# Macaron transformer block with stick-breaking attention between two feed-forward halves

A Trainium2 kernel in Tile, and a series of changes to it. Each change is traced through the code, then its result is given.

The kernel normalises rows, transposes them on the tensor engine and keeps each operand as a rounded part and a remainder (`xh`, `xl`), so that `mm3` forms a product from three matmuls. Both feed-forward halves use seven block products in place of eight: `ffn_in` stores its results to DRAM tiles, and `ffn_out` walks `SEVEN`, accumulates in the `ma` and `mb` PSUM banks and adds half of each result into `x_sb`. The attention phase sorts a plan of small steps, which project q, k and v per head pair, form sigmoid scores, scan them and apply the values. Order comes from tracked reads and writes of tiles, from slots that pass on only when every accessor of the old tile is done, and from `tc.issue_after` edges that queue one instruction behind another on the same engine.

## The inputs

The reference program's inputs, by name, type and shape:

~~~text
x: float32 [1, 1024, 1024]
l0_ff1_norm: float32 [1024]
l0_ff1_w_in: float32 [1024, 5632]
l0_ff1_w_out: float32 [2816, 1024]
l0_mix_norm: float32 [1024]
l0_sb_w_qkv: float32 [1024, 3072]
l0_sb_q_norm: float32 [64]
l0_sb_k_norm: float32 [64]
l0_sb_w_o: float32 [1024, 1024]
l0_ff2_norm: float32 [1024]
l0_ff2_w_in: float32 [1024, 5632]
l0_ff2_w_out: float32 [2816, 1024]
l1_ff1_norm: float32 [1024]
l1_ff1_w_in: float32 [1024, 5632]
l1_ff1_w_out: float32 [2816, 1024]
l1_mix_norm: float32 [1024]
l1_lru_w_in: float32 [1024, 2048]
l1_lru_conv_w: float32 [4, 1024]
l1_lru_conv_b: float32 [1024]
l1_lru_w_r: float32 [16, 64, 64]
l1_lru_b_r: float32 [1024]
l1_lru_w_i: float32 [16, 64, 64]
l1_lru_b_i: float32 [1024]
l1_lru_lambda: float32 [1024]
l1_lru_w_o: float32 [1024, 1024]
l1_ff2_norm: float32 [1024]
l1_ff2_w_in: float32 [1024, 5632]
l1_ff2_w_out: float32 [2816, 1024]
~~~

## The kernel

This version passes the check below.

~~~python
from contextlib import ExitStack, contextmanager, nullcontext
from functools import partial
import concourse.bass as bass
import concourse.tile as tile
from concourse import mybir
from concourse._compat import with_exitstack
from concourse.masks import make_identity
F32 = mybir.dt.float32
F32R = mybir.dt.float32r
I32 = mybir.dt.int32
AF = mybir.ActivationFunctionType
ALU = mybir.AluOpType
AX = mybir.AxisListType
PSUM = bass.MemoryType.PSUM
P = 128
T = 1024
D = 1024
F = 2816
H = 16
DH = 64
NT = T // P
KD = D // P
NJ = F // P
NP = H // 2
EPS = 1e-6
NHALF = 512
ORDER = (4, 5, 6, 7, 0, 1, 2, 3)
BANKS = {"bz": 3, "bq": 2, "bt": 2, "bo": 1, "ka": 2, "kc": 2, "kb": 4, "ma": 4, "mb": 4}
ON_POOL = {"wo0", "wo1", "wo2"}
PARTS = {"a": 10.0, "b": 14.0, "c": 21.0, "d": 16.0}
PAIR = sum(PARTS.values())
UNITS = {"a": (1, 1), "b": (0, 0), "c": (1, 0), "d": (0, 1)}
BEFORE = {"a": (0, 1), "b": (1, 1), "c": (0, 0), "d": (1, 0)}
FILLS = {"a": 4, "b": 6, "c": 8, "d": 6}
LOADS = (("c", 14.0), ("c", 15.0), ("d", 9.0), ("d", 10.0))
SHARES = (
    (("b", 6.0), 4, (0, 7)), (("b", 11.0), 5, (0, 7)), (("c", 3.0), 0, (0, 7)), (("c", 9.0), 1, (0, 7)),
    (("c", 15.0), 6, (0, 8)), (("d", 1.5), 2, (0, 7)), (("d", 5.0), 3, (0, 7)), (("d", 8.5), 4, (7, 8)),
    (("d", 12.5), 5, (7, 8)), (("d", 17.0), 7, (0, 8)),
)
TURN, APPLY = 4.0, 2.3
RAW = 6
RH = 4
H_TILES = 8
U_TILES = 18
PLACES = (9, 10, 11, 12, 8, 13, 14, 15, 4, 5, 6, 7, 3, 0, 2, 1)
IN_TURN = ("ka", "kc", "kb", "ma", "mb")
CHUNK = 256
NQ = NJ // 2
CHUNKS = ((0, 1), (2, 3), (4, 5), (6, 7), (8, 9), (10,))
SEVEN = (
    (5, "ma", True, (((0, 0), -1), ((0, 1), 1))),
    (1, "mb", True, (((0, 0), 1), ((1, 1), 1))),
    (4, "ma", True, (((1, 0), 1),)),
    (3, "mb", True, (((0, 1), 1), ((1, 1), 1))),
    (7, "ma", False, (((0, 0), 1),)),
    (2, "mb", True, (((1, 0), 1), ((1, 1), -1))),
    (6, "ma", True, (((1, 1), 1),)),
)
EARLY_CHUNKS = 3
BY_BLOCK = 3
SOON = 40
ON_POOL_H = {2: (1,), 6: (1, 3, 5)}
LATE = ((2, (0, 1)), (4, (2, 3)))
W_OF = {
    1: ((0, 0), (1, 1), "add"), 2: ((0, 0),), 3: ((0, 1), (1, 1), "subtract"), 4: ((1, 0), (0, 0), "subtract"),
    5: ((1, 1),), 6: ((0, 0), (0, 1), "add"), 7: ((1, 0), (1, 1), "add"),
}
H_OF = {
    1: ((0, 0), (1, 1), "add"), 2: ((0, 1), (1, 1), "add"), 3: ((0, 0),), 4: ((1, 1),), 5: ((0, 0), (1, 0), "add"),
    6: ((0, 1), (0, 0), "subtract"), 7: ((1, 0), (1, 1), "subtract"),
}
PROJECTION = ("wa", "wb", "wc", "wd", "x0", "we", "wf", "wg", "wh", "wi", "wj", "wk", "wl", "x1")
WO_FIRST = ("raw2", "raw3", "raw4", "raw5", "wa", "wd", "wb", "wc")
WO_SECOND = ("we", "wf", "wg", "wh", "wi", "wj", "wk", "wl")
EARLY = ("bq",)
ROUND = ("bq", "bt", "bq", "bt", "bo")
@with_exitstack
def macaron_kernel(ctx, tc, x, g1, w1_in, w1_out, gm, w_qkv, gq, gk, w_o, g2, w2_in, w2_out, out):
    nc = tc.nc
    act, dve, pool_e, pe, sp = nc.scalar, nc.vector, nc.gpsimd, nc.tensor, nc.sync
    cpool = ctx.enter_context(tc.tile_pool(name="cpool", bufs=1))
    dram = ctx.enter_context(tc.tile_pool(name="dram", bufs=1, space=bass.MemoryType.DRAM))
    turn = [0]
    place = {"u": 0, "rp": 0, "raw": 0, "rh": 0, "h": 0}
    def lane(name):
        return pool_e if name in ON_POOL else dve
    @contextmanager
    def pools(*names, side=None):
        with ExitStack() as s:
            yield {n: s.enter_context(tc.tile_pool(name=n, bufs=2, side=side, reuse_waits="tile")) for n in names}
    psum = []
    @contextmanager
    def banks(name):
        with tc.tile_pool(name=name, bufs=1, space=PSUM, reuse_waits="tile") as p:
            psum.append((p, {}))
            yield
            psum.pop()
    @contextmanager
    def as_at(mark):
        now = tc.cur_priority
        tc.cur_priority = mark
        yield
        tc.cur_priority = now
    @contextmanager
    def sooner(n):
        n = min(n, tc.cur_priority)
        tc.cur_priority -= n
        yield
        tc.cur_priority += n
    def bank(tag):
        p, used = psum[-1]
        if tag not in IN_TURN:
            return p.tile([P, NHALF], F32, name=tag, bufs=BANKS[tag])
        i = used[tag] = (used.get(tag, -1) + 1) % BANKS[tag]
        return p.tile([P, NHALF], F32, name=f"{tag}{i}", bufs=1)
    def lay_banks():
        p, _ = psum[-1]
        for tag, i in (("ma", 0), ("ma", 1), ("mb", 0), ("mb", 1), ("ma", 2), ("ma", 3), ("mb", 2), ("mb", 3)):
            p.tile([P, NHALF], F32, name=f"{tag}{i}", bufs=1)
    def any_bank(tags=ROUND):
        turn[0] += 1
        return bank(tags[turn[0] % len(tags)])
    below = cpool.tile([P, 16], F32, name="below")
    ident = cpool.tile([P, P], F32, name="ident")
    make_identity(nc, ident)
    xh = cpool.tile([P, KD, T], F32R, name="xh")
    xl = cpool.tile([P, KD, T], F32R, name="xl")
    above = cpool.tile([P, 104], F32, name="above")
    pool_e.memset(below, 0.0)
    pool_e.memset(above, 0.0)
    x_keep = [dram.tile([T, D], F32, name=f"x_keep{i}") for i in range(2)]
    o_keep = [dram.tile([NP * P, T], F32, name=f"o_keep{n}") for n in "hl"]
    def split(raw, hi, lo, engine=None):
        return (
            act.activation(hi, raw, AF.Copy).ins,
            (engine or dve).tensor_tensor(lo, raw, hi.bitcast(F32), op=ALU.subtract).ins,
        )
    def rsqrt(pool, ss, inv_n, y=None):
        shape = list(ss.shape)
        a, u = (pool.tile(shape, F32, name=f"rs_{n}", bufs=2 if y is None else 1) for n in "au")
        if y is None:
            y = pool.tile(shape, F32, name="rs_y")
            dve.tensor_scalar(a, ss, inv_n, EPS, op0=ALU.mult, op1=ALU.add)
        else:
            act.activation(a, ss, AF.Copy, scale=inv_n, bias=EPS)
        dve.tensor_scalar(y.bitcast(I32), a.bitcast(I32), -0.5, -550020641.0, op0=ALU.mult, op1=ALU.add)
        for _ in range(3):
            dve.scalar_tensor_tensor(out=u, in0=y, scalar=0.5, in1=a, op0=ALU.mult, op1=ALU.mult)
            dve.tensor_tensor(u, u, y, op=ALU.mult)
            dve.scalar_tensor_tensor(out=y, in0=u, scalar=1.5, in1=y, op0=ALU.subtract, op1=ALU.mult)
        return y
    def load_gain(pl, g):
        t = pl["xs"].tile([P, D], F32, name="gain", bufs=1)
        sp.dma_start(t, g.broadcast_to([P, D]))
        return t
    HALVES = [slice(c * NHALF, (c + 1) * NHALF) for c in range(2)]
    def rows(tb):
        return slice(tb * P, (tb + 1) * P)
    def squares(pl, row, tbs, ss, halves=(0, 1)):
        for i, tb in enumerate(tbs):
            for h in halves:
                junk = pl["hs"].tile([P, NHALF], F32, name="hs", bufs=1)
                act.activation(junk, row(tb, h), AF.Square, accum_out=ss[:, i, h : h + 1])
    def rates(pl, row, tbs, ss=None):
        n = len(tbs)
        if ss is None:
            ss = pl["xs"].tile([P, n, 2], F32, name="ss")
            squares(pl, row, tbs, ss)
        st = pl["xs"].tile([P, n], F32, name="st")
        dve.tensor_tensor(st, ss[:, :, 0], ss[:, :, 1], op=ALU.add)
        return rsqrt(pl["xs"], st, 1.0 / D)
    def norm(pl, row, tbs, gain, ss=None, r=None, behind=None):
        if r is None:
            r = rates(pl, row, tbs, ss)
        turns = []
        for i, tb in enumerate(tbs):
            xs = pl["xs"].tile([P, D], F32, name="xs")
            with tc.issue_after(behind) if behind is not None else nullcontext():
                for h in range(2):
                    dve.scalar_tensor_tensor(
                        out=xs[:, HALVES[h]], in0=row(tb, h), scalar=r[:, i : i + 1], in1=gain[:, HALVES[h]],
                        op0=ALU.mult, op1=ALU.mult,
                    )
            turns.append(partial(turned, xs, tb))
        return turns
    def turned(xs, tb, bk, tl=None):
        for d in range(2):
            tp = bank(bk)
            for k in range(4):
                pe.transpose(tp[:, k * P : (k + 1) * P], xs[:, (4 * d + k) * P : (4 * d + k + 1) * P], ident)
            dst = (slice(None), slice(4 * d, 4 * d + 4), slice(tb * P, (tb + 1) * P))
            tp = tp.rearrange("p (k c) -> p k c", c=P)
            split(tp, xh[dst], xl[dst])
            if tl is None:
                continue
            q = (slice(None), slice(None), slice(tb % 4 * P, (tb % 4 + 1) * P))
            t1, t2, t3, t4 = (t[q] for t in tl)
            if tb >= 4:
                act.activation(t4 if d else t1, tp, AF.Copy)
            elif d == 0:
                act.activation(t3, tp, AF.Copy)
                dve.tensor_tensor(t1, tp, t1, op=ALU.subtract)
            else:
                dve.tensor_tensor(t3, tp, t3, op=ALU.subtract)
                dve.tensor_tensor(t2, tp, t1, op=ALU.subtract)
                pool_e.tensor_tensor(t4, t4, t2, op=ALU.subtract)
    def mm3(dst, pairs, start=True, stop=True, onto=False):
        n = len(pairs)
        for i, ((ah, al), (bh, bl)) in enumerate(pairs):
            pe.matmul(dst, ah, bh, start=start and i == 0, stop=False, skip_group_check=onto)
            pe.matmul(dst, ah, bl, start=False, stop=False, skip_group_check=onto)
            pe.matmul(dst, al, bh, start=False, stop=stop and i == n - 1, skip_group_check=onto)
    def mixed(pl):
        return [pl[f"tl{i}"].tile([P, 4, NHALF], F32, name=f"tl{i}", bufs=1) for i in range(4)]
    def in_turn(pl, name, n, shape, dt):
        i = place[name] % n
        place[name] += 1
        return pl[f"{name}{i}"].tile(shape, dt, name=name, bufs=1)
    def raw_tile(pl):
        return in_turn(pl, "raw", RAW, [P, D], F32)
    def stream(pl, w_in, q, part):
        c0 = part * F + q * 2 * P
        halves = []
        for d in range(2):
            raw = raw_tile(pl).rearrange("p (k c) -> p k c", k=4)
            sp.dma_start(
                raw, w_in[d * NHALF : (d + 1) * NHALF, c0 : c0 + 2 * P].rearrange("(k p) c -> p k c", p=P)
            )
            halves.append(raw)
        return halves
    def columns(raw, j):
        return raw[:, :, j * P : (j + 1) * P]
    def operand_raw(pl, w_out, keep, m, c):
        qs = CHUNKS[c]
        n = len(qs)
        w_q = w_out.rearrange("(q j p) c -> p q j c", j=2, p=P)
        parts = []
        for j, h in W_OF[m][:2]:
            parts.append(raw_tile(pl).rearrange("p (q c) -> p q c", q=2)[:, :n])
            sp.dma_start(parts[-1], w_q[:, qs[0] : qs[0] + n, j, HALVES[h]])
        h = in_turn(pl, "rh", RH, [P, D], F32) if "rh0" in pl else raw_tile(pl)
        parts.append(h.rearrange("p (q c) -> p q c", q=2)[:, :n])
        sp.dma_start(parts[-1], keep[m][c])
        return parts
    def u_tile(pl):
        return in_turn(pl, "u", U_TILES, [P, 4, P], F32R)
    def small(pl, name):
        if name == "h":
            return in_turn(pl, "h", H_TILES, [P, NHALF], F32)
        return pl[name].tile([P, NHALF], F32, name=name, bufs={"s": 5, "sf": 4, "g": 5}[name])
    def unit(pl, src, engine, behind=None):
        hi, lo = u_tile(pl), u_tile(pl)
        if behind is not None:
            pool_e.tensor_tensor(lo[:, 0, 0:1], behind, behind, op=ALU.mult)
        split(src, hi, lo, engine)
        return hi, lo
    T0, T1 = HALVES[1], HALVES[0]
    def first_weights(pl, raws, behind=None, at=0):
        place["u"], place["h"] = at, at // 2 % H_TILES
        return {
            (j, part): [unit(pl, columns(raws[part][d], j), pool_e, behind) for d in range(2)]
            for part in range(2)
            for j in range(2)
        }
    def first_pair(pl, us, turns):
        hb = {}
        n = 0
        for t, c in ((0, T0), (1, T1)):
            ps = {key: bank("ka" if key[1] == 0 else "kc") for key in us}
            for c0 in range(0, NHALF, CHUNK):
                cc = slice(c.start + c0, c.start + c0 + CHUNK)
                for i, (key, w) in enumerate(us.items()):
                    if (n, i) in turns:
                        turns[n, i]()
                    mm3(
                        ps[key][:, c0 : c0 + CHUNK],
                        [
                            ((w[k // 4][0][:, k % 4], w[k // 4][1][:, k % 4]), (xh[:, k, cc], xl[:, k, cc]))
                            for k in range(KD)
                        ],
                    )
                n += 1
            for j in range(2):
                h = small(pl, "h")
                g = pl[f"h{(place['h'] + 3) % H_TILES}"].tile([P, NHALF], F32, name="h", bufs=1)
                act.activation(g, ps[j, 0], AF.Silu)
                dve.tensor_tensor(h, ps[j, 1], g, op=ALU.mult)
                hb[j, t] = h
        return hb
    def ffn_in(pl, w_in, keep, tl, hb, right, last):
        def put(q, hb, behind=None):
            c = next(i for i, qs in enumerate(CHUNKS) if q in qs)
            for m in (3, 4, 1, 2, 6, 5, 7):
                of = H_OF[m]
                src = hb[of[0]]
                if len(of) == 3:
                    src = small(pl, "h")
                    if behind is not None:
                        dve.tensor_scalar(src[:, 0:1], behind, 1.0, None, op0=ALU.mult)
                    dve.tensor_tensor(src, hb[of[0]], hb[of[1]], op=getattr(ALU, of[2]))
                sp.dma_start(keep[m][c][:, q - CHUNKS[c][0], :], src)
        parts = []
        for i in (0, 1, 3):
            hi, lo = (pl[f"t{i}{n}"].tile([P, 4, NHALF], F32R, name=f"t{i}{n}", bufs=1) for n in "hl")
            for k in (slice(0, 2), slice(2, 4)):
                split(tl[i][:, k], hi[:, k], lo[:, k])
            parts.append([(hi[:, k], lo[:, k]) for k in range(4)])
        split(tl[2], xh[:, 0:4, T1], xl[:, 0:4, T1])
        right.close()
        def quarter(d, c):
            return [(xh[:, 4 * d + k, c], xl[:, 4 * d + k, c]) for k in range(4)]
        b11, b21, b22 = quarter(0, T0), quarter(1, T0), quarter(1, T1)
        t1, t2, t4 = parts
        t3 = quarter(0, T1)
        def prepare(raw, behind=None):
            a11, a12, a21, a22 = (columns(raw[d], j) for j in range(2) for d in range(2))
            f = {}
            us = {}
            def mix(n, x, y, op):
                f[n] = small(pl, "sf").rearrange("p (k c) -> p k c", c=P)
                if behind is not None:
                    dve.tensor_scalar(f[n][:, 0, 0:1], behind, 1.0, None, op0=ALU.mult)
                dve.tensor_tensor(f[n], x, y, op=op)
            us["a11"] = unit(pl, a11, pool_e)
            mix("s1", a21, a22, ALU.add)
            us["s1"] = unit(pl, f["s1"], pool_e)
            mix("s2", f["s1"], a11, ALU.subtract)
            us["a12"] = unit(pl, a12, pool_e)
            us["s2"] = unit(pl, f["s2"], pool_e)
            mix("s4", a12, f["s2"], ALU.subtract)
            us["s4"] = unit(pl, f["s4"], pool_e)
            mix("s3", a11, a21, ALU.subtract)
            us["s3"] = unit(pl, f["s3"], pool_e)
            us["a22"] = unit(pl, a22, pool_e)
            return us
        def product(b, w, xs, fresh):
            mm3(b, [((w[0][:, k], w[1][:, k]), xs[k]) for k in range(4)], start=fresh, onto=not fresh)
        def seven(us, result):
            def copy(b):
                s = small(pl, "s")
                act.activation(s, b, AF.Copy)
                return s
            def out(j, t, b, s):
                dve.tensor_tensor(result(j, t), b, s, op=ALU.add)
            a, c = bank("ka"), bank("kc")
            product(a, us["a11"], b11, True)
            s1 = copy(a)
            product(c, us["s1"], t1, True)
            s5 = copy(c)
            b = bank("kb")
            product(b, us["a12"], b21, True)
            out(0, 0, b, s1)
            product(a, us["s2"], t2, False)
            s2 = copy(a)
            product(c, us["s4"], b22, False)
            out(0, 1, c, s2)
            product(a, us["s3"], t3, False)
            s3 = copy(a)
            out(1, 1, a, s5)
            b = bank("kb")
            product(b, us["a22"], t4, True)
            out(1, 0, b, s3)
        more = ExitStack()
        pl = pl | more.enter_context(pools("sf", "s", "g", side="right"))
        before = hb
        for q in range(1, NQ):
            gs, hb = {}, {}
            def gate(j, t):
                gs[j, t] = small(pl, "g")
                return gs[j, t]
            def up(j, t):
                hb[j, t] = small(pl, "h")
                return hb[j, t]
            with sooner(SOON if q == 1 else 0):
                us = prepare(stream(pl, w_in, q, 0))
            seven(us, gate)
            if q == 1:
                put(0, before, gs[0, 0][:, 0:1])
            for g in gs.values():
                act.activation(g, g, AF.Silu)
            us = prepare(stream(pl, w_in, q, 1), before[1, 1][:, 0:1] if q == 1 else None)
            if q == NQ - 1:
                last()
            seven(us, up)
            for k, h in hb.items():
                pool_e.tensor_tensor(h, h, gs[k], op=ALU.mult)
            put(q, hb)
        more.close()
    def ffn_out(pl, w_out, keep, x_from, ahead, at):
        place["rp"] = 0
        x_sb = [pl[f"x{h}"].tile([P, NT, NHALF], F32, name=f"x{h}", bufs=1) for h in range(2)]
        def room(n):
            i = PLACES[place["rp"] % len(PLACES)]
            place["rp"] += 1
            return pl[f"rp{i}"].tile([P, 2, NHALF], F32R, name="rp", bufs=1)[:, :n]
        def operands(m, c):
            n = len(CHUNKS[c])
            *w, h = ahead.pop((m, c), None) or operand_raw(pl, w_out, keep, m, c)
            if len(w) == 2:
                dve.tensor_tensor(w[0], w[0], w[1], op=getattr(ALU, W_OF[m][2]))
            wh, wl, hh, hl = (room(n) for _ in range(4))
            marks = *split(w[0], wh, wl, pool_e), *split(h, hh, hl, pool_e if c in ON_POOL_H.get(m, ()) else dve)
            return (wh, wl), (hh, hl), marks
        def load(th, h):
            for tb in range(4 * (1 - th), 4 * (1 - th) + 4):
                sp.dma_start(x_sb[h][:, tb, :], x_from[rows(tb), HALVES[h]])
        def finish_late(m, result, ops, part):
            c, ts = LATE[part]
            for t in ts:
                with tc.issue_after(ops[c][2][3]):
                    result(t)
            with tc.issue_after(ops[-1][2][0]), tc.issue_after(ops[-1][2][2]):
                at(x_sb, m, f"end {part}", ops)
        open_banks = {}
        loaded = set()
        for m, tag, fresh, goes in SEVEN:
            last = m == SEVEN[-1][0]
            late = m == SEVEN[-2][0]
            if fresh:
                open_banks[tag] = [bank(tag) for _ in range(4)]
            bs = open_banks[tag]
            ops = [operands(m, c) for c in range(len(CHUNKS))]
            for (th, h), _ in goes:
                if (th, h) not in loaded:
                    load(th, h)
                    loaded.add((th, h))
            def add(ts, cs):
                for c in cs:
                    (wh, wl), (hh, hl), _ = ops[c]
                    for i, q in enumerate(CHUNKS[c]):
                        for t in ts:
                            s = slice(t * P, (t + 1) * P)
                            mm3(
                                bs[t], [((hh[:, i, s], hl[:, i, s]), (wh[:, i], wl[:, i]))],
                                fresh and q == 0, q == NQ - 1, not fresh,
                            )
            def result(t, bs=bs, goes=goes):
                for (th, h), sign in goes:
                    xc = x_sb[h][:, 4 * (1 - th) + t, :]
                    dve.scalar_tensor_tensor(out=xc, in0=bs[t], scalar=0.5 * sign, in1=xc, op0=ALU.mult, op1=ALU.add)
            if last:
                late_result(ops, 0)
            n = len(CHUNKS) - BY_BLOCK if last else len(CHUNKS)
            for c in range(n):
                add(range(4), [c])
                at(x_sb, m, c, ops)
                if last and c == 0:
                    late_result(ops, 1)
            for t in range(4):
                add([t], range(n, len(CHUNKS)))
                if not late:
                    result(t)
                if last:
                    at(x_sb, m, f"block {t}", ops)
            if late:
                late_result = partial(finish_late, m, result)
            else:
                at(x_sb, m, "end", ops)
    def keeps(name):
        return {
            m: [dram.tile([P, len(qs), NHALF], F32, name=f"{name}_{m}_{c}") for c, qs in enumerate(CHUNKS)]
            for m in range(1, 8)
        }
    STREAM = (
        *(f"u{i}" for i in range(8, 16)), *(f"h{i}" for i in range(H_TILES)), *(f"u{i}" for i in range(8)),
        *(f"u{i}" for i in range(16, U_TILES)),
    )
    SECOND = (*(f"rh{i}" for i in range(RH)), *(f"rp{i}" for i in range(len(PLACES))), "x0", "x1")
    RAWS = [f"raw{i}" for i in range(RAW)]
    MIXED = [f"tl{i}" for i in (0, 1, 3, 2)]
    SPLIT = [f"t{i}{n}" for i in (0, 1, 3) for n in "hl"]
    def early(pl, w_out, keep, ahead):
        for c in range(EARLY_CHUNKS):
            m = SEVEN[0][0]
            ahead[m, c] = operand_raw(pl, w_out, keep, m, c)
    keep = keeps("k1")
    pending = []
    with pools(*RAWS) as pr:
        ops = {}
        right = ExitStack()
        tl = mixed(right.enter_context(pools(*MIXED, side="right")))
        with banks("ps1"), pools(*STREAM) as pa:
            with pools("x") as px, pools("xs", "hs", side="right") as pl:
                rows_of = {}
                def load_x(tbs):
                    for tb in tbs:
                        rows_of[tb] = px["x"].tile([P, D], F32, name="x", bufs=NT)
                        sp.dma_start(rows_of[tb], x[rows(tb), :])
                def normed(tbs):
                    pending.extend(norm(pl, lambda tb, h: rows_of[tb][:, HALVES[h]], tbs, gain))
                def turn_rows(tbs):
                    while pending:
                        pending.pop(0)("kb", tl)
                    if tbs:
                        normed(tbs)
                load_x(ORDER[:2])
                gain = load_gain(pl, g1)
                ahead = [stream(pr, w1_in, 0, 0)]
                load_x(ORDER[2:4])
                ahead.append(stream(pr, w1_in, 0, 1))
                load_x(ORDER[4:])
                for tb in ORDER[:2]:
                    normed((tb,))
                us = first_weights(pa | pr, ahead, pending[1].args[0][:, D - 1 :])
                turn_rows(ORDER[2:4])
                at = {(0, 3): 4, (1, 1): 6, (2, 1): 8}
                hb = first_pair(
                    pa | pr, us, {w: lambda i=i: turn_rows(ORDER[i : i + 2]) for w, i in at.items()}
                )
            with pools(*SPLIT) as pt:
                ffn_in(pa | pr | pt, w1_in, keep, tl, hb, right, lambda: early(pr, w1_out, keep, ops))
        late, stores = [], []
        norms = ExitStack()
        pn = norms.enter_context(pools("xs", "hs", side="right"))
        with banks("ps2"), pools(*SECOND) as pl:
            lay_banks()
            gain_m = load_gain(pn, gm)
            half = pn["xs"].tile([P, 4, 2], F32, name="half", bufs=1)
            def at(x_sb, m, where, ops):
                def row(tb, h):
                    return x_sb[h][:, tb, :]
                def store(tbs, hs):
                    for tb in tbs:
                        for h in hs:
                            sp.dma_start(x_keep[0][rows(tb), HALVES[h]], row(tb, h))
                def turn_rows(bk, n):
                    for _ in range(n):
                        pending.pop(0)(bk)
                if (m, where) == (7, "end"):
                    pending.extend(norm(pn, row, (4, 5), gain_m))
                    store((4, 5, 6, 7), (0, 1))
                elif (m, where) == (2, 2):
                    turn_rows("ma", 2)
                elif (m, where) == (2, 3):
                    late.append(rates(pn, row, (6, 7)))
                elif (m, where) == (6, 0):
                    pending.extend(norm(pn, row, (6, 7), gain_m, r=late.pop(), behind=ops[4][2][3]))
                elif m == 2 and str(where).startswith("end"):
                    ts = slice(*((0, 2), (2, 4))[int(where[-1])])
                    squares(pn, row, range(4)[ts], half[:, ts], (0,))
                elif m == 6 and str(where).startswith("block"):
                    t = int(where[-1])
                    turn_rows("mb", (2, 0, 0, 1)[t])
                    squares(pn, row, (t,), half[:, t : t + 1], (1,))
                    last_norm = lambda: pending.extend(norm(pn, row, (t,), gain_m, half[:, t : t + 1]))
                    if t < 3:
                        last_norm()
                    else:
                        late.append(last_norm)
                    stores.append(partial(store, (t,), (0, 1)))
            ffn_out(pl | pr, w1_out, keep, x, ops, at)
    on_banks = ExitStack()
    on_banks.enter_context(banks("psa"))
    seen = cpool.tile([P, 2], F32, name="seen")
    marks = []
    with ExitStack() as stack:
        pl = dict(stack.enter_context(pools(
            "raw_qkv", "wq1", "wq0", "wq2", "wq3", "vst0", "qk1", "qk0", "vst1", "sq", "st1", "st0",
        )))
        g_sb = []
        for nm, src in (("gq", gq), ("gk", gk)):
            t = cpool.tile([P, 1], F32, name=nm + "_sb")
            sp.dma_start(t, src)
            g_sb.append(t)
        def weights_of(p, state, behind, after=None):
            wh, wl = state["wq"] = {}, {}
            def step(n, k):
                if k % 4 == 0:
                    wq = pl[f"wq{(2 * p + k // 4) % 4}"]
                    state["h"], state["l"] = (wq.tile([P, 4, 3 * P], F32R, name=f"wq{n}", bufs=1) for n in "hl")
                h_, l_ = state["h"], state["l"]
                raw = pl["raw_qkv"].tile([P, 2, 3, P], F32, name="raw_qkv")
                src = w_qkv[k * P : (k + 2) * P, :].rearrange("(k p) (a c) -> p k a c", p=P, a=3)
                for i in range(2):
                    state["loaded"] = sp.dma_start(raw[:, i], src[:, i, :, p * P : (p + 1) * P]).ins
                ks = slice(k % 4, k % 4 + 2)
                raw = raw.rearrange("p k a c -> p k (a c)")
                for engine, to, f in behind[n]:
                    there = f().to_broadcast([P, 2])
                    engine.tensor_tensor((h_, l_)[to][:, ks, 0], there, there, op=ALU.mult)
                with tc.issue_after(after[k]) if after and k in after else nullcontext():
                    act.activation(h_[:, ks], raw, AF.Copy)
                for i in range(2):
                    k_ = k % 4 + i
                    pool_e.tensor_tensor(l_[:, k_, :], raw[:, i, :], h_[:, k_, :].bitcast(F32), op=ALU.subtract)
                    wh[k + i], wl[k + i] = h_[:, k % 4 + i, :], l_[:, k % 4 + i, :]
            return [partial(step, i // 2, k) for i, k in enumerate((4, 6, 0, 2) if p == 0 else (0, 2, 4, 6))]
        def qkv(p, state):
            def start(half):
                if half:
                    state["v"] = pl[f"vst{p % 2}"].tile([P, NT, 4, DH], F32R, name="vst", bufs=1)
                state["qk", half] = pl[f"qk{half}"].tile([P, 4, 6, DH], F32, name=f"qk{half}", bufs=1)
                state["ssq"] = pl["sq"].tile([P, 4, 4], F32, name="ssq", bufs=1)
            def step(half, i, ks):
                if i == 0 and ks.start == 0:
                    start(half)
                if ks.start == 0:
                    state["ps"] = bank("bq")
                room, ps = state["ps"][:, 3 * P :], state["ps"][:, : 3 * P]
                wh, wl = state["wq"]
                t = rows(half * 4 + i)
                mm3(ps, [((xh[:, k, t], xl[:, k, t]), (wh[k], wl[k])) for k in ks], ks.start == 0, ks.stop == KD)
                if ks.stop == KD:
                    finish(half, i, ps, room)
            def finish(half, i, ps, room):
                qk, ssq, vst = state["qk", half], state["ssq"], state["v"]
                sq = pl["sq"].tile([P, 4, DH], F32, name="sq")
                act.activation(sq.rearrange("p a b -> p (a b)"), ps[:, : 2 * P], AF.Square)
                act.activation(qk[:, i, 0:4].rearrange("p a b -> p (a b)"), ps[:, : 2 * P], AF.Copy)
                pv = ps[:, 2 * P :].rearrange("p (a b) -> p a b", b=DH)
                vh = vst[:, half * 4 + i, 0:4:3, :]
                state["evacuated"] = act.activation(vh, pv, AF.Copy).ins
                dve.tensor_tensor(vst[:, half * 4 + i, 1:3, :], pv, vh.bitcast(F32), op=ALU.subtract)
                dve.tensor_reduce(out=ssq[:, i, :], in_=sq, axis=AX.X, op=ALU.add)
                if i < 3:
                    return
                y = rsqrt(pl["sq"], ssq.rearrange("p a b -> p (a b)"), 1.0 / DH, room[:, :16])
                y = y.rearrange("p (a b) -> p a b", b=4)
                r = state["r"] = pl["sq"].tile([P, 4, 4], F32, name="r", bufs=1)
                dve.tensor_scalar(r[:, :, 0:2], y[:, :, 2:4], 1.0, None, op0=ALU.mult)
                rk = r[:, :, 0:1].unsqueeze(3).to_broadcast([P, 4, 2, DH])
                kv = qk[:, :, 2:3, :].to_broadcast([P, 4, 2, DH])
                pool_e.tensor_tensor(qk[:, :, 4:6, :], kv, rk, op=ALU.mult)
                for to in (2, 3):
                    rk = r[:, :, 1:2].to_broadcast([P, 4, DH])
                    pool_e.tensor_tensor(qk[:, :, to, :], qk[:, :, 3, :], rk, op=ALU.mult)
                f = state["f", half] = pl["sq"].tile([P, 2, 4, 2], F32, name=f"f{half}")
                for n, c in enumerate((0.125, -0.125)):
                    dve.tensor_scalar(f[:, n], y[:, :, 0:2], c, None, op0=ALU.mult)
            return [
                partial(step, half, i, ks)
                for half in (1, 0)
                for i in range(4)
                for ks in (range(0, 3), range(3, 6), range(6, KD))
            ]
        def turned_qk(qk, a0):
            tp = bank("bz")
            for i in range(4):
                src = qk[:, i, a0 : a0 + 2, :].rearrange("p a b -> p (a b)")
                pe.transpose(tp[:, i * P : (i + 1) * P], src, ident)
            return tp
        def parts(tp, g, hi, lo):
            act.activation(hi, tp, AF.Copy, scale=g)
            dve.scalar_tensor_tensor(out=lo, in0=tp, scalar=g, in1=hi.bitcast(F32), op0=ALU.mult, op1=ALU.subtract)
        def prep_q(state, half):
            tp = turned_qk(state["qk", half], 0)
            for i in range(2):
                own, other = slice(i * DH, (i + 1) * DH), slice((1 - i) * DH, (2 - i) * DH)
                q_s = state["q", i, half] = pl[f"st{half}"].tile([P, NHALF], F32R, name=f"q_s{half}")
                parts(tp[own], g_sb[0][own], q_s[own], q_s[other])
        def prep_k(state, hd, half):
            kh_s, kl_s = state["k", hd, half] = [
                pl[f"st{half}"].tile([P, NHALF], F32R, name=f"k{n}_s{half}") for n in "hl"
            ]
            parts(turned_qk(state["qk", half], 4 - 2 * hd), g_sb[1], kh_s, kl_s)
        def scores(state, hd, half):
            w = state["w", hd, half] = {}
            def step(tb, kb):
                L = T - tb * P
                if kb == half:
                    t = pl["w"].tile([P, T - tb % 4 * P], F32, name=f"w{hd}{tb % 4}", bufs=1)
                    om = t[:, L : 2 * L] if half else pl["om"].tile([P, T], F32, name="om")
                    state["om"], w[tb] = om, t[:, :L]
                om, wt = state["om"], w[tb]
                q = state["q", hd, half][:, (tb % 4) * P : (tb % 4 + 1) * P]
                s0 = max(tb * P, kb * NHALF)
                n = (kb + 1) * NHALF - s0
                c0 = s0 - tb * P
                off = P if n == P else 0
                z = bank("bz")
                keys = slice(s0 - off - kb * NHALF, NHALF)
                for i in range(2):
                    pe.matmul(z[:, : off + n], q, state["k", hd, kb][i][:, keys], start=i == 0, stop=i == 1)
                z = z[:, off : off + n]
                for to, sign in ((wt[:, c0 : c0 + n], 0), (z, 1)):
                    act.activation(to, z, AF.Sigmoid, scale=state["f", half][:, sign, tb % 4, hd : hd + 1])
                least = first[:, P : P + 1].to_broadcast([P, n]) if c0 else first[:, :n]
                dve.tensor_tensor_scan(
                    om[:, c0 : c0 + n], z, least, initial=om[:, c0 - 1 : c0] if c0 else 0.0,
                    op0=ALU.mult, op1=ALU.max,
                )
                if c0 == 0:
                    pool_e.memset(wt[:, 0:1], 0.0)
                c1 = max(c0, 1)
                pool_e.tensor_tensor(wt[:, c1 : c0 + n], wt[:, c1 : c0 + n], om[:, c1 - 1 : c0 + n - 1], op=ALU.mult)
            return [partial(step, tb, kb) for tb in range(half * 4, half * 4 + 4) for kb in range(half, 2)]
        def values(state, p, hd, half):
            own, other = slice(hd * DH, (hd + 1) * DH), slice((1 - hd) * DH, (2 - hd) * DH)
            tb0 = half * 4
            now = {}
            def blocks(sb):
                return min(4, sb - tb0 + 1)
            def turn(sbs):
                w = state["w", hd, half]
                tp = bank("bt")
                n = 0
                for sb in sbs:
                    for i in range(max(blocks(sb), 2)):
                        c = (sb - tb0 - i) * P
                        src = w[tb0 + i][:, c : c + P] if i < blocks(sb) else first[:, P : 2 * P]
                        pe.transpose(tp[:, n : n + P], src, ident)
                        n += P
                th, tl = now[sbs] = [pl["th"].tile([P, NHALF], F32R, name=n) for n in ("th", "tl")]
                split(tp[:, :n], th[:, :n], tl[:, :n])
            def apply(sbs):
                if hd == 0 and sbs[0] == NT - 1:
                    state["o", half] = pl["o"].tile([P, NHALF], F32, name=f"o{half}", bufs=1)
                if sbs[0] == NT - 1:
                    now["o"] = bank("bo")
                ot = now["o"]
                c = 0
                ts = now.pop(sbs)
                for sb in sbs:
                    n = max(blocks(sb), 2) * P
                    vv = state["v"][:, sb, 2 * hd : 2 * hd + 2, :].rearrange("p a b -> p (a b)")
                    for i, t in enumerate(ts):
                        start, stop = sb == NT - 1 and i == 0, sb == tb0 and i == 1
                        pe.matmul(ot[:, :n], vv, t[:, c : c + n], start=start, stop=stop)
                    c += n
                if sbs[-1] > tb0:
                    return
                o = state["o", half]
                act.activation(o[own, :], ot[other, :], AF.Copy)
                dve.tensor_tensor(o[own, :], ot[own, :], o[own, :], op=ALU.add)
                if hd == 1 and p < NP - 1:
                    oh, ol = (
                        pl["w"].tile([P, T - i * P], F32R, name=f"w1{i}", bufs=1)[:, :NHALF] for i in (2, 3)
                    )
                    split(o, oh, ol)
                    for to, src in zip(o_keep, (oh, ol)):
                        sp.dma_start(to[rows(p), HALVES[half]], src.bitcast(F32))
                elif hd == 1:
                    split(o, xh[:, p, HALVES[half]], xl[:, p, HALVES[half]])
            groups = [(sb,) for sb in range(NT - 1, tb0 + 1, -1)] + [(tb0 + 1, tb0)]
            return [(partial(turn, sbs), partial(apply, sbs)) for sbs in groups]
        def load_o(half):
            for i in range(NP - 1):
                for to, src in zip((xh, xl), o_keep):
                    sp.dma_start(to[:, i, HALVES[half]].bitcast(F32), src[rows(i), HALVES[half]])
        states = [{} for _ in range(NP)]
        plan = []
        def spread(steps, t0, t1, at=0.5):
            plan.extend((t0 + (t1 - t0) * (i + at) / len(steps), f) for i, f in enumerate(steps))
        steps = qkv(0, states[0])
        last_x = ((pool_e, 0, lambda: xl[:, KD - 1, T - P : T - P + 1].bitcast(F32)),)
        for f in weights_of(0, states[0], ((), last_x)):
            f()
        with tc.issue_after(states[0]["loaded"]):
            for f in stores:
                f()
        first_q = ((pool_e, 0, lambda: states[0]["qk", 1][:, 0, 0, 0:1]),)
        evacuated = {}
        loads = weights_of(1, states[1], (first_q, first_q), evacuated)
        for i, f in enumerate(steps[:12]):
            f()
            if i == 8:
                evacuated[6] = states[0]["evacuated"]
            if i == 2:
                pending.pop(0)("bt")
                late.pop()()
            elif i in (5, 7, 9, 11):
                loads.pop(0)()
        while pending:
            pending.pop(0)("bt")
        norms.close()
        pl.update(stack.enter_context(pools("om", "w", "first", "th", "o")))
        first = pl["first"].tile([P, NHALF], F32, name="first", bufs=1)
        pool_e.memset(first, 0.0)
        dve.tensor_copy(first[:, :P], ident)
        spread(steps[12:], -30.0, -11.0)
        for p in range(-1, NP):
            this = states[p] if p >= 0 else None
            nxt = states[p + 1] if p < NP - 1 else None
            start, t = {}, PAIR * p
            for part, span in PARTS.items():
                start[part], t = t, t + span
            def put(part, t, f):
                plan.append((start[part] + t, f))
            for part, span in PARTS.items():
                state = nxt if part == "d" else this
                if state is not None:
                    spread(scores(state, *UNITS[part]), start[part], start[part] + span, 0.5)
                if this is not None:
                    groups = values(this, p, *BEFORE[part])
                    for i, (to_turn, to_apply) in enumerate(groups):
                        t = TURN + (span - TURN) * i / len(groups)
                        put(part, t, to_turn)
                        put(part, t + APPLY, to_apply)
            if nxt is not None:
                if p >= 0:
                    fills = qkv(p + 1, nxt)
                    for part, span in PARTS.items():
                        for i in range(FILLS[part]):
                            put(part, (span - (3.0 if part == "d" else 0.0)) * (i + 0.5) / FILLS[part], fills.pop(0))
                put("c", 15.0, partial(prep_q, nxt, 1))
                put("c", 17.5 if p >= 0 else 20.0, partial(prep_k, nxt, 0, 1))
                put("d", 8.0, partial(prep_k, nxt, 1, 1))
            if this is not None:
                put("a", 5.0, partial(prep_q, this, 0))
                put("a", 7.5, partial(prep_k, this, 0, 0))
                put("b", 8.0, partial(prep_k, this, 1, 0))
            if 0 <= p < NP - 2:
                held = (
                    ((dve, 0, lambda s=nxt: s["r"][:, 0, 0:1]), (pool_e, 1, lambda s=nxt: s["qk", 1][:, 0, 4, 0:1])),
                    ((pool_e, 0, lambda s=nxt: s["qk", 0][:, 2, 0, 0:1]),),
                )
                for at, f in zip(LOADS, weights_of(p + 2, states[p + 2], held)):
                    put(*at, f)
            if p == NP - 2:
                def note(i, f):
                    pool_e.tensor_tensor(seen[:, i : i + 1], f(), f(), op=ALU.mult)
                put("c", 14.0, partial(note, 0, lambda s=nxt: s["qk", 1][:, 0, 4, 0:1]))
                put("d", 1.0, partial(note, 1, lambda s=nxt: s["k", 0, 1][1][:, 0:1].bitcast(F32)))
                put("c", 10.0, partial(load_o, 1))
                put("d", 15.5, lambda: marks.append(tc.cur_priority))
            if p == NP - 1:
                put("a", 2.5, partial(load_o, 0))
                for at, _, _ in SHARES:
                    put(*at, lambda: marks.append(tc.cur_priority))
        for _, f in sorted(plan, key=lambda e: e[0]):
            f()
    right = ExitStack()
    tl = mixed(right.enter_context(pools(*MIXED, side="right")))
    keep = keeps("k2")
    after = ExitStack()
    pr = after.enter_context(pools(*RAWS))
    pn = norms.enter_context(pools("xs", "hs", side="right"))
    with pools(*PROJECTION) as pl:
        pl = pl | pr | pn
        x_sb = [pl[f"x{h}"].tile([P, NT, NHALF], F32, name=f"x{h}", bufs=1) for h in range(2)]
        def out_weights(c, k, rooms):
            raw = pl[f"raw{k // 2 % 2}"].tile([P, D], F32, name="raw", bufs=1)
            sp.dma_start(
                raw.rearrange("p (k c) -> p k c", k=2),
                w_o[k * P : (k + 2) * P, c].rearrange("(k p) c -> p k c", p=P),
            )
            h_, l_ = (pl[n].tile([P, D], F32R, name=n.rstrip("2345"), bufs=1) for n in rooms[k : k + 2])
            if c is HALVES[0] and k < 6:
                there = seen[:, k // 2 : k // 2 + 1] if k < 4 else wo[-1][1][:, 0:1].bitcast(F32)
                pool_e.tensor_tensor((l_ if k < 4 else h_)[:, 0:1], there, there, op=ALU.mult)
            split(raw, h_, l_, lane(f"wo{k // 2}") if c is HALVES[0] else dve)
            return [(h_[:, s], l_[:, s]) for s in HALVES]
        def project(tb, ks, h, tags):
            o = any_bank(tags)
            t = rows(tb)
            mm3(o, [((xh[:, k, t], xl[:, k, t]), wo[k]) for k in ks])
            dve.tensor_tensor(x_sb[h][:, tb, :], o, x_sb[h][:, tb, :], op=ALU.add)
        wo = []
        place["raw"] = 2
        for k in range(0, NP, 2):
            with as_at(marks[0]):
                wo += out_weights(HALVES[0], k, WO_FIRST)
        with as_at(marks[0]):
            for tb in ORDER:
                sp.dma_start(x_sb[0][:, tb, :], x_keep[0][rows(tb), HALVES[0]])
        for i, (_, tb, pairs) in enumerate(SHARES):
            with as_at(marks[1 + i]):
                project(tb, range(*pairs), 0, EARLY if i + 1 < len(SHARES) else ("bt",))
        for tb in ORDER:
            sp.dma_start(x_sb[1][:, tb, :], x_keep[0][rows(tb), HALVES[1]])
        gain = load_gain(pl, g2)
        for tb in ORDER[4:]:
            project(tb, range(NP - 1, NP), 0, ROUND)
        wo = []
        for k in range(0, NP, 2):
            wo += out_weights(HALVES[1], k, WO_SECOND)
        ahead = [stream(pr, w2_in, 0, part) for part in range(2)]
        for i, tb in enumerate(ORDER):
            project(tb, range(NP), 1, ("bt",))
            for bk in ("bz", "bz" if i == 6 else "bq")[: len(pending)]:
                pending.pop(0)(bk, tl)
            for h, c in enumerate(HALVES):
                sp.dma_start(x_keep[1][rows(tb), c], x_sb[h][:, tb, :])
            if i % 2:
                pending.extend(norm(pl, lambda tb, h: x_sb[h][:, tb, :], ORDER[i - 1 : i + 1], gain))
    on_banks.close()
    def turn_rest():
        while pending:
            pending.pop(0)("kb", tl)
        norms.close()
    ops = {}
    with banks("ps3"), pools(*STREAM) as pa:
        hb = first_pair(pa | pr, first_weights(pa | pr, ahead, at=8), {(0, 3): turn_rest})
        with pools(*SPLIT) as pt:
            ffn_in(pa | pr | pt, w2_in, keep, tl, hb, right, lambda: early(pr, w2_out, keep, ops))
    with banks("ps4"), pools(*SECOND) as pl:
        lay_banks()
        def at(x_sb, m, where, ops):
            tbs, hs = (), ()
            if (m, where) == (7, "end"):
                tbs, hs = (4, 5, 6, 7), (0, 1)
            elif (m, where) == (2, "end 0"):
                tbs, hs = (0, 1), (0,)
            elif (m, where) == (2, "end 1"):
                tbs, hs = (2, 3), (0,)
            elif m == 6 and str(where).startswith("block"):
                tbs, hs = (int(where[-1]),), (1,)
            for tb in tbs:
                for h in hs:
                    sp.dma_start(out[rows(tb), HALVES[h]], x_sb[h][:, tb, :])
        ffn_out(pl | pr, w2_out, keep, x_keep[1], ops, at)
    after.close()
def kernel(**inputs):
    import numpy as np
    import concourse.bacc as bacc
    from concourse.bass_utils import run_bass_kernel_spmd
    def row(g):
        return np.asarray(g).reshape(1, D)
    def twice(g):
        return np.ascontiguousarray(np.concatenate([g, g]).reshape(P, 1))
    arrays = {
        "x": np.ascontiguousarray(np.asarray(inputs["x"])[0, ::-1]),
        "g1": row(inputs["l0_ff1_norm"]),
        "w1_in": inputs["l0_ff1_w_in"],
        "w1_out": inputs["l0_ff1_w_out"],
        "gm": row(inputs["l0_mix_norm"]),
        "w_qkv": inputs["l0_sb_w_qkv"],
        "gq": twice(inputs["l0_sb_q_norm"]),
        "gk": twice(inputs["l0_sb_k_norm"]),
        "w_o": inputs["l0_sb_w_o"],
        "g2": row(inputs["l0_ff2_norm"]),
        "w2_in": inputs["l0_ff2_w_in"],
        "w2_out": inputs["l0_ff2_w_out"],
    }
    arrays = {k: np.ascontiguousarray(v) for k, v in arrays.items()}
    nc = bacc.Bacc("TRN2", target_bir_lowering=False, num_devices=1, dynamic_dma_scratch_size=2048)
    aps = {
        k: nc.dram_tensor(k, v.shape, mybir.dt.from_np(v.dtype), kind="ExternalInput").ap()
        for k, v in arrays.items()
    }
    aps["out"] = nc.dram_tensor("out", (T, D), F32, kind="ExternalOutput").ap()
    with tile.TileContext(nc) as tc:
        macaron_kernel(tc, **aps)
    r = run_bass_kernel_spmd(nc, [arrays], core_ids=[0])
    return np.ascontiguousarray(r.results[0]["out"][::-1])[None]
~~~

## The check

Each version is built for the chip and then run in the instruction-level simulator with its race detector on. The run must end, and the outputs must be finite and agree with the reference within bounds. A version can fail by a data race (a PSUM bank conflict among them), a semaphore race, a deadlock, NaN or inf, wrong values, a read of memory that it has not written, or a refusal by the build. The simulator fills memory that was never written with NaN and refuses most reads of bytes that still belong to an earlier tile. Tile gives a tile its slot at its first write; tiles of one tag take their slots in the order in which the code first writes them, while other ready work may be reordered; a deadlock over slots is found when the kernel is built.

## Change 1, to the kernel above

~~~diff
--- before.py
+++ after.py
@@ -169,7 +169,10 @@
             squares(pl, row, tbs, ss)
         st = pl["xs"].tile([P, n], F32, name="st")
         dve.tensor_tensor(st, ss[:, :, 0], ss[:, :, 1], op=ALU.add)
-        return rsqrt(pl["xs"], st, 1.0 / D)
+        y = pl["xs"].tile([P, n], F32, name="rs_y")
+        pool_e.tensor_scalar(st, st, 1.0 / D, EPS, op0=ALU.mult, op1=ALU.add)
+        pool_e.tensor_tensor(y, st, y, op=ALU.pow)
+        return y
     def norm(pl, row, tbs, gain, ss=None, r=None, behind=None):
         if r is None:
             r = rates(pl, row, tbs, ss)
~~~

The change replaces the `rsqrt` call in `rates` with a scale-and-add and a `pow` on `pool_e`, writing a new `rs_y` tile. Two things are to be checked: whether the exponent operand of the `pow` holds -0.5 when it is read, and whether the in-place `pool_e` update of `st` is ordered after the `dve` add that fills it.

`y = pl["xs"].tile([P, n], F32, name="rs_y")` only declares a tile. The next lines scale `st` and then issue `pool_e.tensor_tensor(y, st, y, op=ALU.pow)`, with base `st`, exponent `y` and output `y`. No line of `rates` writes -0.5 anywhere. The tile takes its slot at its first write, which is this same power, so the exponent is read from bytes that nothing has written. The first `normed((tb,))` already does this, with n = 1 and 128 elements.

`st` is written by the `dve` add, then read and rewritten by `pool_e.tensor_scalar`, then read by the power. Each is a tracked dependency, so the scaling waits for the add. Between the two `pool_e` instructions every element stays in its own partition, and the power waits for the scaling in the same way. The base is therefore the mean square plus `EPS`.

The exponent alone is at fault. A chip would raise the base to whatever the slot held, so the rates would be wrong there as well. The simulator stops at the read of `y`.

Verdict: it reads memory that it has not written, or goes out of bounds.

Result: the version read memory that it had not written, or went out of bounds.

~~~text
RuntimeError: Attempt to read data for sbuf tensor rs_y_274 (id: 32) accessed memory that's uninitialized
~~~

## Change 2, to the kernel above

~~~diff
--- before.py
+++ after.py
@@ -439,14 +439,12 @@
                 for (th, h), sign in goes:
                     xc = x_sb[h][:, 4 * (1 - th) + t, :]
                     dve.scalar_tensor_tensor(out=xc, in0=bs[t], scalar=0.5 * sign, in1=xc, op0=ALU.mult, op1=ALU.add)
-            if last:
-                late_result(ops, 0)
             n = len(CHUNKS) - BY_BLOCK if last else len(CHUNKS)
             for c in range(n):
                 add(range(4), [c])
                 at(x_sb, m, c, ops)
-                if last and c == 0:
-                    late_result(ops, 1)
+                if last and c < 2:
+                    late_result(ops, c)
             for t in range(4):
                 add([t], range(n, len(CHUNKS)))
                 if not late:
~~~

The change drops the `late_result(ops, 0)` call ahead of the last product's chunk loop and issues parts 0 and 1 after chunks 0 and 1. Two things are to be checked: whether both parts run once each before `turn_rows("mb", ...)` reuses the `mb` banks, and whether `x_sb` and `half` have the late contributions before the last product's block steps read them.

In the last product, m = 6, `n` is 6 - 3 = 3, so `c` runs 0, 1, 2 and `late_result(ops, c)` fires at 0 and 1, once per part. The parts read the four banks `mb0` to `mb3` of product 2. `turn_rows("mb", (2, 0, 0, 1)[t])` first runs in the block loop, and its two rows take `mb0` to `mb3` again. Each bank has one slot, released only after all accessors of the old tile, including the late reads traced earlier. The `dve` splits they queue behind, of chunks 2 and 4, need rooms and loads, and chunk 4's rooms come free after chunk 0's matmuls into `ma`. Nothing there waits on the late reads of `mb`.

Part 0 adds into rows 0 and 1 of both `x_sb` tiles, part 1 into rows 2 and 3, and `squares` then fills column 0 of `half`. Block `t` adds product 6, fills column 1 and normalises from `half[:, t : t + 1]`, block 3 later through `late`. It is traced after both parts, so its reads wait for them. The norm at `(6, 0)` touches rows 6 and 7 only.

Verdict: it passes the check.

Result: the version passed the check.

## Change 3, on top of change 2

~~~diff
--- before.py
+++ after.py
@@ -61,7 +61,7 @@
 BY_BLOCK = 3
 SOON = 40
 ON_POOL_H = {2: (1,), 6: (1, 3, 5)}
-LATE = ((2, (0, 1)), (4, (2, 3)))
+LATE = ((4, (0, 1)), (4, (2, 3)))
 W_OF = {
     1: ((0, 0), (1, 1), "add"), 2: ((0, 0),), 3: ((0, 1), (1, 1), "subtract"), 4: ((1, 0), (0, 0), "subtract"),
     5: ((1, 1),), 6: ((0, 0), (0, 1), "add"), 7: ((1, 0), (1, 1), "add"),
@@ -126,9 +126,11 @@
     make_identity(nc, ident)
     xh = cpool.tile([P, KD, T], F32R, name="xh")
     xl = cpool.tile([P, KD, T], F32R, name="xl")
-    above = cpool.tile([P, 104], F32, name="above")
+    above = cpool.tile([P, 96], F32, name="above")
+    power = cpool.tile([P, 1], F32, name="power")
     pool_e.memset(below, 0.0)
     pool_e.memset(above, 0.0)
+    pool_e.memset(power, -0.5)
     x_keep = [dram.tile([T, D], F32, name=f"x_keep{i}") for i in range(2)]
     o_keep = [dram.tile([NP * P, T], F32, name=f"o_keep{n}") for n in "hl"]
     def split(raw, hi, lo, engine=None):
@@ -150,6 +152,12 @@
             dve.tensor_tensor(u, u, y, op=ALU.mult)
             dve.scalar_tensor_tensor(out=y, in0=u, scalar=1.5, in1=y, op0=ALU.subtract, op1=ALU.mult)
         return y
+    def root(pool, ss, inv_n):
+        n = ss.shape[-1]
+        a, y = (pool.tile([P, n], F32, name=f"rs_{i}", bufs=b) for i, b in (("a", 4), ("y", 2)))
+        pool_e.tensor_scalar(a, ss, inv_n, EPS, op0=ALU.mult, op1=ALU.add)
+        pool_e.tensor_tensor(y, a, power.to_broadcast([P, n]), op=ALU.pow)
+        return y
     def load_gain(pl, g):
         t = pl["xs"].tile([P, D], F32, name="gain", bufs=1)
         sp.dma_start(t, g.broadcast_to([P, D]))
@@ -162,17 +170,17 @@
             for h in halves:
                 junk = pl["hs"].tile([P, NHALF], F32, name="hs", bufs=1)
                 act.activation(junk, row(tb, h), AF.Square, accum_out=ss[:, i, h : h + 1])
-    def rates(pl, row, tbs, ss=None):
+    def rates(pl, row, tbs, ss=None, pooled=False):
         n = len(tbs)
         if ss is None:
             ss = pl["xs"].tile([P, n, 2], F32, name="ss")
             squares(pl, row, tbs, ss)
         st = pl["xs"].tile([P, n], F32, name="st")
-        dve.tensor_tensor(st, ss[:, :, 0], ss[:, :, 1], op=ALU.add)
-        return rsqrt(pl["xs"], st, 1.0 / D)
-    def norm(pl, row, tbs, gain, ss=None, r=None, behind=None):
+        (pool_e if pooled else dve).tensor_tensor(st, ss[:, :, 0], ss[:, :, 1], op=ALU.add)
+        return root(pl["xs"], st, 1.0 / D) if pooled else rsqrt(pl["xs"], st, 1.0 / D)
+    def norm(pl, row, tbs, gain, ss=None, r=None, behind=None, pooled=False):
         if r is None:
-            r = rates(pl, row, tbs, ss)
+            r = rates(pl, row, tbs, ss, pooled)
         turns = []
         for i, tb in enumerate(tbs):
             xs = pl["xs"].tile([P, D], F32, name="xs")
@@ -518,7 +526,7 @@
             def at(x_sb, m, where, ops):
                 def row(tb, h):
                     return x_sb[h][:, tb, :]
-                def store(tbs, hs):
+                def store(row, tbs, hs):
                     for tb in tbs:
                         for h in hs:
                             sp.dma_start(x_keep[0][rows(tb), HALVES[h]], row(tb, h))
@@ -526,12 +534,12 @@
                     for _ in range(n):
                         pending.pop(0)(bk)
                 if (m, where) == (7, "end"):
-                    pending.extend(norm(pn, row, (4, 5), gain_m))
-                    store((4, 5, 6, 7), (0, 1))
+                    pending.extend(norm(pn, row, (4, 5), gain_m, pooled=True))
+                    store(row, (4, 5, 6, 7), (0, 1))
                 elif (m, where) == (2, 2):
                     turn_rows("ma", 2)
                 elif (m, where) == (2, 3):
-                    late.append(rates(pn, row, (6, 7)))
+                    late.append(rates(pn, row, (6, 7), pooled=True))
                 elif (m, where) == (6, 0):
                     pending.extend(norm(pn, row, (6, 7), gain_m, r=late.pop(), behind=ops[4][2][3]))
                 elif m == 2 and str(where).startswith("end"):
@@ -541,12 +549,12 @@
                     t = int(where[-1])
                     turn_rows("mb", (2, 0, 0, 1)[t])
                     squares(pn, row, (t,), half[:, t : t + 1], (1,))
-                    last_norm = lambda: pending.extend(norm(pn, row, (t,), gain_m, half[:, t : t + 1]))
+                    last_norm = lambda: pending.extend(norm(pn, row, (t,), gain_m, half[:, t : t + 1], pooled=True))
                     if t < 3:
                         last_norm()
                     else:
                         late.append(last_norm)
-                    stores.append(partial(store, (t,), (0, 1)))
+                    stores.append(partial(store, row, (t,), (0, 1)))
             ffn_out(pl | pr, w1_out, keep, x, ops, at)
     on_banks = ExitStack()
     on_banks.enter_context(banks("psa"))
@@ -742,7 +750,8 @@
             plan.extend((t0 + (t1 - t0) * (i + at) / len(steps), f) for i, f in enumerate(steps))
         steps = qkv(0, states[0])
         last_x = ((pool_e, 0, lambda: xl[:, KD - 1, T - P : T - P + 1].bitcast(F32)),)
-        for f in weights_of(0, states[0], ((), last_x)):
+        added = ((pool_e, 1, lambda: stores[0].args[0](0, 0)[:, 0:1]),)
+        for f in weights_of(0, states[0], (added, last_x)):
             f()
         with tc.issue_after(states[0]["loaded"]):
             for f in stores:
~~~

The change adds `root`, a `pool_e` reciprocal square root used by the mixer norms through `pooled=True`, sets both `LATE` entries to chunk 4, and adds a mark reading `x_sb` to the first `weights_of`. Two things are to be checked: whether the `x_sb` bytes that `added` reads still belong to that tile, and whether the `rs_a` and `rs_y` slots in `pn["xs"]` serve every live rate.

`weights_of` uses `added` for n = 0, the steps k = 4 and 6, and reads `row(0, 0)[:, 0:1]`, a column of `x_sb[0]`. Its last writer is part 0's `dve` add, traced earlier, so `pool_e` waits for it. The pools of `SECOND` have closed, but a tile's bytes pass on only after all its accessors, and the `stores` and `late.pop()()` read `x_sb` later still. The value put into `l_[:, ks, 0]` is overwritten by the `pool_e` subtract.

In `pn["xs"]` every rate comes from `root`, so `rs_a` always asks for 4 slots and `rs_y` for 2. Six rates are made: rows (4, 5), (6, 7), 0, 1, 2 and 3. The third `rs_y` takes the first's slot, last read by the norm at `(7, "end")`; the fourth takes the second's, read at `(6, 0)`; the fifth and sixth take those of rows 0 and 1, whose norms are traced before. `rs_a` ends at its power, and `power` holds -0.5. Both `LATE` edges name chunk 4's `dve` split, which waits on no late read of `mb`.

Verdict: it passes the check.

Result: the version passed the check.

## Change 4, to the kernel above

~~~diff
--- before.py
+++ after.py
@@ -61,7 +61,7 @@
 BY_BLOCK = 3
 SOON = 40
 ON_POOL_H = {2: (1,), 6: (1, 3, 5)}
-LATE = ((2, (0, 1)), (4, (2, 3)))
+LATE = ((4, (0, 1)), (4, (2, 3)))
 W_OF = {
     1: ((0, 0), (1, 1), "add"), 2: ((0, 0),), 3: ((0, 1), (1, 1), "subtract"), 4: ((1, 0), (0, 0), "subtract"),
     5: ((1, 1),), 6: ((0, 0), (0, 1), "add"), 7: ((1, 0), (1, 1), "add"),
~~~

The change makes part 0 of the late result issue behind the splits of chunk 4 instead of chunk 2. Two things are to be checked: whether the `dve` split marked by `ops[4][2][3]` can complete without anything that waits on part 0's `result`, and whether the `mb` banks of that part are read before `turn_rows("mb", ...)` writes them again.

`ON_POOL_H[6]` is `(1, 3, 5)`, so chunk 4's `ops[4][2][3]` is a `dve` subtract, and `result` is a `dve` instruction queued behind it. Six products of 24 rooms come to 144, a multiple of 16, so product 6 starts `PLACES` afresh and its chunk 4 takes chunk 0's four rooms. The split therefore waits for chunk 0's matmuls. These write four fresh `ma` banks, free once product 7's results and, in the first half, the transposes of rows 4 and 5 from `turn_rows("ma", 2)` are read out. Product 2 adds only into rows 0 to 3, so none of this reads what part 0 writes. The wait forms no circle.

Part 0 reads `mb0` and `mb1`, and `late_result(ops, 0)` is traced before the chunk loop. `turn_rows("mb", (2, 0, 0, 1)[t])` comes in the block loop, where two rows take `mb0` to `mb3`. Each has one slot, and the old tile is released only when every accessor is done, so the transposes wait for both reads. The later issue point changes neither reader nor value, only when the additions run.

Verdict: it passes the check.

Result: the version passed the check.
